# A change to a kernel

A Trainium2 kernel in raw Bass. Each change is traced through the code before it is run; then its result is given, and at the end why.

## The inputs

From the reference program:

~~~python
D_MODEL = 1024
BATCH = 1
SEQ = 512
DEPTH = 2
CTX_LEN = 256
GRID_W = 64
N_BRANCH = 4
BRANCH_W = D_MODEL // N_BRANCH
MLA_HEADS = 4
MLA_NOPE = 64
MLA_ROPE = 32
MLA_V = 64
MLA_Q_LORA = 256
MLA_KV_LORA = 128
ML_HEADS = 4
ML_DH = 64
ML_CONV = 3
ML_CHUNK = 64
GLA_HEADS = 4
GLA_DK = 32
GLA_DV = 64
GLA_RANK = 16
GLA_TAU = 16.0
GLA_CHUNK = 64
DIFF_HEADS = 4
DIFF_DQK = 32
DIFF_DV = 64
ROPE_DIM = 32
ROPE_BASE = 10000.0
Q_BLOCK = 128
N_EXPERTS = 16
EC_CAPACITY = 2
EXPERT_FF = 1408
NEG_BIG = -1e30
EPS = 1e-6
MLA_COLS = (MLA_Q_LORA, MLA_KV_LORA, MLA_ROPE)
ML_COLS = (2 * ML_HEADS * ML_DH, ML_HEADS * ML_DH, ML_HEADS * ML_DH, 2 * ML_HEADS, 2 * ML_HEADS)
GLA_COLS = (GLA_HEADS * GLA_DK, GLA_HEADS * GLA_DK, GLA_HEADS * GLA_DV, GLA_HEADS * GLA_DV, 2 * GLA_RANK)
DIFF_COLS = (DIFF_HEADS * 2 * DIFF_DQK, DIFF_HEADS * 2 * DIFF_DQK, DIFF_HEADS * DIFF_DV)
MIXER_COLS = (sum(MLA_COLS), sum(ML_COLS), sum(GLA_COLS), sum(DIFF_COLS))
N_IN = sum(MIXER_COLS)
~~~

The reference program's inputs, by name, type and shape:

~~~text
x: float32 [1, 512, 1024]
c: float32 [1, 1024]
ctx: float32 [1, 256, 1024]
c_ctx: float32 [1024]
w_ada: float32 [2, 1024, 6144]
b_ada: float32 [2, 6144]
g_mix_pre: float32 [2, 1024]
g_mix_post: float32 [2, 1024]
g_ffn_pre: float32 [2, 1024]
g_ffn_post: float32 [2, 1024]
w_in: float32 [2, 1024, 3024]
g_q_lat: float32 [2, 256]
w_uq: float32 [2, 256, 384]
g_kv_lat: float32 [2, 128]
w_ukv: float32 [2, 128, 512]
w_conv: float32 [2, 3, 512]
b_conv: float32 [2, 512]
b_igate: float32 [2, 2, 4]
b_fgate: float32 [2, 2, 4]
g_mlstm_out: float32 [2, 256]
w_alpha2: float32 [2, 2, 16, 128]
b_alpha: float32 [2, 2, 128]
g_gla_out: float32 [2, 256]
diff_lambda: float32 [2, 4, 32]
g_diff_out: float32 [2, 256]
w_branch: float32 [2, 4, 256, 1024]
w_gate: float32 [2, 1024, 4096]
b_gate: float32 [2, 4096]
w_out: float32 [2, 1024, 1024]
w_router: float32 [2, 1024, 16]
w_e_gate: float32 [2, 16, 1024, 1408]
w_e_up: float32 [2, 16, 1024, 1408]
w_e_down: float32 [2, 16, 1408, 1024]
~~~

## The kernel

This version passes the check below. Parts that the changes do not touch are left out, as marked.

~~~python
import math
from contextlib import ExitStack
import numpy as np
import concourse.bass as bass
from concourse import mybir
F32 = mybir.dt.float32
ALU = mybir.AluOpType
AF = mybir.ActivationFunctionType
AX = mybir.AxisListType
P = 128
D = 1024
KD = D // P
CTX, LAT = 256, 512
T = CTX + LAT
NT = T // P
# ... lines 16 to 19 left out
NF = FF // P
CAP_L, CAP_C = 2 * LAT // NE, 2 * CTX // NE
# ... lines 22 to 24 left out
SLOTS = 3
SLOT = KD * 512
# ... lines 27 to 46 left out
PK = {}
_at = 0
for _n, _w in _PACK:
    PK[_n] = (_at, _w)
    _at += _w
PACK_W = _at
_CONST = [("ident", 128), ("ones", 128), ("m_fwd", 128), ("m_bwd", 128), ("heads", 4), ("cos", 64), ("sin", 64),
          ("iota", 64), ("tokens", NT), ("resets", 768), ("rows", 1024), ("eps", 1), ("halves", 2), ("maps", 2)]
CO = {}
_at = 0
for _n, _w in _CONST:
    CO[_n] = (_at, _w)
    _at += _w
CONST_W = _at
def constants():
    c = np.zeros((P, CONST_W), np.float32)
    def put(name, a):
        s, w = CO[name]
        c[:a.shape[0], s:s + w] = a
    put("ident", np.eye(P, dtype=np.float32))
    put("ones", np.ones((P, P), np.float32))
    s, t = np.mgrid[0:P, 0:P]
    same = (s // 64) == (t // 64)
    put("m_fwd", (same & (s <= t)).astype(np.float32))
    put("m_bwd", (same & (s >= t)).astype(np.float32))
    put("heads", (np.arange(P)[:, None] // 32 == np.arange(4)[None]).astype(np.float32))
    tok = np.arange(LAT)
    pos = np.stack([tok // 64, tok % 64], -1).astype(np.float32)
    inv = (10000.0 ** (-np.arange(8, dtype=np.float32) / 8)).astype(np.float32)
    ang = (pos[..., None] * inv).astype(np.float32).reshape(4, P, 16)
    put("cos", np.cos(ang).transpose(1, 0, 2).reshape(P, 64))
    put("sin", np.sin(ang).transpose(1, 0, 2).reshape(P, 64))
    put("iota", np.broadcast_to(np.arange(1, 65, dtype=np.float32), (P, 64)))
    put("tokens", (np.arange(NT)[None] * P + np.arange(P)[:, None]).astype(np.float32))
    put("resets", np.broadcast_to((np.arange(T) % 64 != 0).astype(np.float32), (P, T)))
    rows = np.zeros((8, 8, P), np.float32)
    rows[np.arange(8), np.arange(8)] = 1
    put("rows", rows.reshape(8, 1024))
    put("eps", np.full((P, 1), EPS, np.float32))
    halves = np.zeros((64, 2), np.float32)
    halves[[0, 1, 32, 33], [0, 1, 0, 1]] = 1
    put("halves", halves)
    put("maps", (np.arange(P)[:, None] // 32 % 2 == np.arange(2)[None]).astype(np.float32))
    return c
class Order:
    def __init__(self, eng, sems, own):
        self.eng, self.sems, self.own = eng, sems, own
        self.n, self.k, self.per, self.e = {}, {}, {}, None
    def value(self, name, add):
# ... lines 96 to 106 left out
        self.e, self.per, self.k = e, per, {}
# ... lines 108 to 111 left out
def hybrid_layers(nc, I, out, stop=None):
    ctx = ExitStack()
    with ctx:
        def sb(name, cols):
            return ctx.enter_context(nc.sbuf_tensor(name, [P, cols], F32))
# ... lines 117 to 119 left out
        ring = sb("ring", SLOTS * SLOT)
# ... lines 121 to 136 left out
        psum = ctx.enter_context(nc.psum_tensor("psum", [P, 4096], F32))
        banks = [psum[:, i * 512:(i + 1) * 512] for i in range(8)]
        def cc(name):
            s, w = CO[name]
            return const[:, s:s + w]
# ... lines 142 to 144 left out
        ident, ones = cc("ident"), cc("ones")
        names = ["dve_order", "act_order", "pool_order", "a_done", "a_free", "d_done", "d_free", "x_free", "row_free", "pv_done",
# ... lines 147 to 153 left out
                 "rows_in", "rows_t", "xs", "gu", "silu", "hid", "hid_t", "hid_f", "ys", "ys_a", "ys_d", "scat", "put"] + [f"f_back{t}" for t in range(NT)]
        sems = {n: ctx.enter_context(nc.semaphore(n)) for n in names}
# ... lines 156 to 170 left out
        def slot(n, w=512, k=KD):
            s = (n % SLOTS) * SLOT
            return ring[:, s:s + k * w].rearrange("p (k n) -> p k n", k=k)
        def run(n, cols):
            s = (n % SLOTS) * SLOT
            return ring[:, s:s + cols]
# ... lines 177 to 179 left out
        marks = {}
        rings = {"a": [(0, tuple(range(8)))], "d": [(0, (3, 4, 5))], "g": [(0, (6, 7))], "t": [(0, (6, 7))]}
        def ring_bank(kind, n):
            start, of = [r for r in rings[kind] if r[0] <= n][-1]
            return banks[of[(n - start) % len(of)]]
        def score_bank(maps, i):
            at = (0, 6)[i % 2] if maps == 1 else 0
            return psum[:, at * 512:at * 512 + maps * T]
        def segs(L, queries=False):
            return [(CTX, LAT)] if (L == DEPTH - 1 and queries) else [(CTX, LAT), (0, CTX)]
        def qtiles(L):
            return list(range(CT if L == DEPTH - 1 else 0, NT))
        def chunks(L):
            return range(CTX if L == DEPTH - 1 else 0, T, 256)
# ... lines 194 to 216 left out
        def area(start, cols):
            assert start + cols <= WORK_W, (start, cols)
            return work[:, start:start + cols]
        def views(spec):
            at, d = 0, {}
            for n, w in spec:
                d[n] = area(at, w)
                at += w
# ... lines 225 to 259 left out
        gI, gF = area(13504, T), area(13504 + T, T)
        g_q, g_k = area(0, T), area(T, T)
        g_lg = area(2 * T, 2 * T).rearrange("p (d t) -> p d t", d=2)
        g_t1, g_t2 = area(4 * T, T), area(5 * T, T)
        g_a = area(6 * T, 2 * T).rearrange("p (d t) -> p d t", d=2)
        g_qd = area(6 * T, T)
        g_ki = area(7 * T, T)
        g_qm = area(8 * T, 4 * T).rearrange("p (h t) -> p h t", h=4)
        g_ke = area(12 * T, T)
        g_v = area(13 * T, NT * 256).rearrange("p (t c) -> p t c", t=NT)
        g_S = area(15 * T, 12 * 256).rearrange("p (c n) -> p c n", c=12)
        g_y = area(19 * T, NT * 256).rearrange("p (t c) -> p t c", t=NT)
        g_A = (area(21 * T, 512), g_t1[:, 0:512])
        g_sl = area(21 * T + 512, 256)
        g_sc = area(15 * T, NT * 256)
        d_q = area(17 * T, 4 * T).rearrange("p (m i t) -> p m i t", m=2, i=2)
        d_k = area(2 * T, 2 * T).rearrange("p (i t) -> p i t", i=2)
        d_v = area(4 * T, NT * 256).rearrange("p (t h c) -> p t h c", t=NT, h=4)
        d_y = area(6 * T, NT * 256).rearrange("p (t c) -> p t c", t=NT)
        d_sc = area(8 * T, NT * 256)
        d_tm = area(8 * T, NT * 512).rearrange("p (t c) -> p t c", t=NT)
        d_tmp = area(12 * T, 4 * 256)
        d_P = area(12 * T, 4 * T).rearrange("p (b m t) -> p b m t", b=2, m=2)
# ... lines 283 to 339 left out
        def _(pe):
# ... lines 341 to 349 left out
            def ring(kind, of):
                pe.wait_ge(sems[kind + "_free"], st[kind])
                rings[kind].append((st[kind], of))
# ... lines 353 to 374 left out
            def transpose_tiles(kind, src, tiles, rows=P):
                b = job(kind)
                for i, t in enumerate(tiles):
                    ins = pe.transpose(b[0:rows, i * P:(i + 1) * P], src(t), ident)
# ... lines 379 to 397 left out
            def ada_rows(q):
# ... lines 399 to 402 left out
                for k in range(KD):
                    at = 32 * (k % 2)
                    ins = pe.matmul(b[at:at + 32, :], s_sc[:, k, :], w[:, k, :], start=(k < 2), stop=(k >= KD - 2))
                ins.then_inc(sems["a_done"], 1)
                used(n)
            def ada_turn(q):
                pe.wait_ge(sems["mrow"], c.nth("mrow"))
                b = job("a")
                for m in range(4):
                    ins = pe.matmul(b[:, 2 * m:2 * m + 2], s_mrow[0:64, q % 2, m * P:(m + 1) * P], cc("halves")[0:64, :],
# ... lines 413 to 441 left out
            def mla(L):
# ... lines 443 to 450 left out
                def squares_of(rows, tiles):
                    b = job("a")
                    for t in tiles:
                        for i in rows:
                            ins = pe.matmul(b[:, t:t + 1], a_sq[:, i, t * P:(t + 1) * P], ones[:, 0:1],
                                            start=(i == rows[0]), stop=(i == rows[-1]))
# ... lines 457 to 465 left out
                def queries(t):
# ... lines 467 to 469 left out
                    ins.then_inc(sems["d_done"], 1)
# ... lines 471 to 476 left out
                ins.then_inc(sems["d_done"], 1)
# ... lines 478 to 490 left out
                ring("d", (3, 4))
                ring("a", (2, 5))
                attention(L, [(h, t) for h in range(4) for t in QT], 1,
                          lambda it, m: a_qT[0:96, it[0], it[1] * P:(it[1] + 1) * P],
                          lambda it, m, off, n: a_kT[0:96, it[0], off:off + n],
                          lambda it, b: a_P[:, b, :], a_PT, a_v)
                finish_transposes(a_y)
            def attention(L, items, maps, q, k, p, PT, v):
                def scores(i, it):
                    n = sum(n for _, n in key_pieces(it[1]))
                    if st["s"] >= groups:
                        pe.wait_ge(sems["s_free"], st["s"] - groups + 1)
                    st["s"] += 1
                    b = score_bank(maps, i)
                    for m in range(maps):
                        at = 0
                        while at < n:
                            ln = min(n - at, 512 - (m * T + at) % 512)
                            ins = pe.matmul(b[:, m * T + at:m * T + at + ln], q(it, m), k(it, m, at, ln), start=True, stop=True)
                            at += ln
                    ins.then_inc(sems["s_done"], 1)
                def turn(i, it):
                    pe.wait_ge(sems["att_p"], c.nth("att_p"))
                    if maps == 2:
                        pe.wait_ge(sems["att_a"], c.nth("att_a"))
                    keys = range(sum(n for _, n in key_pieces(it[1])) // P)
                    for first in range(0, len(keys), 4):
                        transpose_tiles("d", lambda t: p(it, i % 2)[:, t * P:(t + 1) * P], keys[first:first + 4])
                    marks[("T", L, maps, it)] = st["d"]
                def weigh(it):
                    pe.wait_ge(sems["d_free"], st["d"])
                    b = job("d")
                    keys = range(sum(n for _, n in key_pieces(it[1])) // P)
                    for t in keys:
                        ins = pe.matmul(b[:, 0:64], PT[:, t * P:(t + 1) * P], v[:, t, it[0], :],
                                        start=(t == 0), stop=(t == len(keys) - 1))
                    ins.then_inc(sems["d_done"], 1)
                pe.wait_ge(sems["s_free"], st["s"])
                groups = 3 - maps
                scores(0, items[0])
                if maps == 1:
                    scores(1, items[1])
                for i, it in enumerate(items):
                    if maps == 2:
                        if i + 1 < len(items):
                            scores(i + 1, items[i + 1])
                        turn(i, it)
                        merge_units(L, item_units(L, i))
                        weigh(it)
                        continue
                    turn(i, it)
                    if i + 2 < len(items):
                        scores(i + 2, items[i + 2])
                    weigh(it)
# ... lines 545 to 553 left out
                ring("a", (0, 1, 2))
                ring("d", (3, 4, 5))
            def mlstm(L):
# ... lines 557 to 569 left out
                ring("g", (0, 1, 2))
# ... lines 571 to 573 left out
                for part, src in enumerate((m_g, m_F)):
                    for d in range(2):
                        for t in range(NT):
                            at = part * 96 + (d * NT + t) * 8
                            ins = pe.transpose(b[:, at:at + 8], src[0:8, d, t * P:(t + 1) * P], ident[0:8, 0:8])
                ins.then_inc(sems["d_done"], 1)
                pe.wait_ge(sems["ml_qk"], c.nth("ml_qk"))
                quota = ml_quota(L)
                def products(h, j):
                    hp = (h % 2) * 64
                    for off, n in (QS if j < CT else QS[:1]):
                        b = job("d")
                        pe.matmul(b[:, 0:n], m_qk[hp:hp + 64, 2 + h // 2, j * P:(j + 1) * P],
                                       m_qk[hp:hp + 64, h // 2, off:off + n], start=True, stop=True).then_inc(sems["d_done"], 1)
                for h in range(4):
                    products(h, 0)
                    for j in range(NT):
# ... lines 591 to 599 left out
                        for d in range(2):
                            ts = ml_tiles(L, d, j)
                            for t in ts:
                                ins = pe.matmul(banks[6 + d][:, t * 65:t * 65 + 65], m_W[:, j % 2, d, t * P:(t + 1) * P],
                                                m_v[:, j, h, :], start=(j == 0 and t == ts[0]),
                                                stop=(j == ml_last(d, t)), skip_group_check=True)
# ... lines 606 to 609 left out
                ring("g", (6, 7))
            def gla(L):
# ... lines 612 to 634 left out
                ring("g", (6, 7, 0, 1, 2))
                for d in range(2):
# ... lines 637 to 641 left out
                    pe.wait_ge(sems["d_free"], st["d"])
                    for i in range(11):
# ... lines 644 to 646 left out
                        pe.matmul(b[:, 0:256], g_ke[r:r + 64, t * P:(t + 1) * P], g_v[r:r + 64, t, :],
                                       start=True, stop=True).then_inc(sems["d_done"], 1)
                        if i == 5:
                            merge_units(L, at_states // 2)
                    merge_units(L, at_states - at_states // 2)
                    stir("g", 8)
                    pe.wait_ge(sems["gl_state"], c.nth("gl_state"))
                    def scores(t):
                        b = job("d")
                        pe.matmul(b[:, :].rearrange("p (h c) -> p h c", h=4), g_ki[:, t * P:(t + 1) * P],
                                       g_qm[:, :, t * P:(t + 1) * P], start=True, stop=True).then_inc(sems["d_done"], 1)
                    scores(QT[0])
                    for i, t in enumerate(QT):
                        if i + 1 < len(QT):
                            scores(QT[i + 1])
                        merge_units(L, at_step[i])
                        pe.wait_ge(sems["gl_att"], c.nth("gl_att"))
                        b = job("d")
                        for r in range(2):
                            pe.matmul(b[r * 64:r * 64 + 64, 0:256], g_qd[:, t * P + r * 64:t * P + r * 64 + 64],
                                      g_S[:, 2 * t + r, :], start=True, stop=False, skip_group_check=True)
                        for h in range(4):
                            ins = pe.matmul(b[:, h * 64:h * 64 + 64], g_A[i % 2][:, h * P:(h + 1) * P],
                                            g_v[:, t, h * 64:h * 64 + 64], start=False, stop=True, skip_group_check=True)
                        ins.then_inc(sems["d_done"], 1)
# ... lines 672 to 674 left out
                ring("g", (6, 7))
            def diff(L):
# ... lines 677 to 690 left out
                for i in range(2):
                    for off, n in QS:
                        transpose_tiles("a", lambda t: d_tm[:, t, i * P:(i + 1) * P], seg_tiles(off, n))
                    for off, n in SEG:
                        transpose_tiles("a", lambda t: d_tm[:, t, 256 + i * P:256 + (i + 1) * P], seg_tiles(off, n))
                all_free("a")
                def q(it, m):
                    r = it[0] % 2 * 64
                    return d_q[r:r + 64, m, it[0] // 2, it[1] * P:(it[1] + 1) * P]
                def k(it, m, off, n):
                    r = it[0] % 2 * 64
                    return d_k[r:r + 64, it[0] // 2, off:off + n]
                attention(L, [(h, t) for h in range(4) for t in QT], 2, q, k, lambda it, b: d_P[:, b, 0, :], d_PT, d_v)
                merge_units(L, DF_END)
                finish_transposes(d_y)
            def merge(L):
                ring("g", (5, 6, 7))
                merge_units(L, MG_ROWS)
# ... lines 709 to 712 left out
                ring("d", (3, 4, 5))
# ... lines 714 to 723 left out
                def route(t):
# ... lines 725 to 729 left out
                    if t == QT[-1]:
                        ins.then_inc(sems["d_done"], 1)
# ... lines 732 to 757 left out
            def moe(L):
                pe.wait_ge(sems["aff"], c.nth("aff"))
                for off, n in QS:
# ... lines 761 to 763 left out
                    ins.then_inc(sems["d_done"], 1)
# ... lines 765 to 769 left out
                ins.then_inc(sems["d_done"], 1)
                stir("a", 4)
                pe.wait_ge(sems["a_free"], st["a"])
                pe.wait_ge(sems["d_free"], st["d"])
# ... lines 774 to 793 left out
                def expert(e, last):
# ... lines 795 to 815 left out
                    def turn_hidden(g):
# ... lines 817 to 819 left out
                        for j in range(2 if two else 0):
                            rows = P if 4 * g + 2 + j < NF else 64
# ... lines 822 to 824 left out
                    def down(i):
# ... lines 826 to 830 left out
                        for k in range(kk):
                            f = 4 * i + k
                            at = 4 * i + ((0, 2, 1, 3)[k] if two else k)
# ... lines 834 to 878 left out
            for L in range(DEPTH):
                SEG, QS, QT = segs(L), segs(L, True), qtiles(L)
# ... lines 881 to 905 left out
        def _(act):
            c = Order(act, sems, "act_order")
            st = {"unit": 0}
            def do(*a, **kw):
                c.seq(act.activation(*a, **kw))
            def copy(dst, src):
                c.seq(act.activation(dst, src, AF.Copy))
# ... lines 913 to 928 left out
            def gates(L, count):
                for _ in range(count):
# ... lines 931 to 936 left out
                    do(gb[:, n % 2, :], ring_bank("g", n - 1)[:, 0:256], AF.Tanh, scale=0.5, bias=pk("b_gate")[:, n_ * 8 + dt:n_ * 8 + dt + 1])
                    act.sem_inc(sems["gate"], 1)
            def square(src, t, junk):
                do(junk, src, AF.Square, accum_out=s_ssq[:, t:t + 1])
            def tile_root(t):
                root("ms", s_rt[:, t:t + 1], s_ms[:, t:t + 1], "rt")
            def evict_tile(t, s):
# ... lines 944 to 946 left out
                for k in range(4):
                    do(HT[:, k, t * P:(t + 1) * P], b[:, k * P:(k + 1) * P], AF.Identity,
                       scale=s_A[:, s, j, k:k + 1], bias=s_B[:, s, j, k:k + 1])
                act.sem_inc(sems["a_free"], 1)
            def root(need, dst, src, ready):
                act.wait_ge(sems[need], c.nth(need))
                do(dst, src, AF.Sqrt)
                act.sem_inc(sems[ready], 1)
            def norm_mod(L, s):
                for k in range(KD):
                    for off, n in SEG:
# ... lines 958 to 960 left out
                        do(HT[:, k, off:off + n], b[:, 0:n], AF.Identity, scale=s_A[:, s, j, k:k + 1], bias=s_B[:, s, j, k:k + 1])
                        act.sem_inc(sems["a_free"], 1)
            def softplus_parts(dst, src, need, ready):
                act.wait_ge(sems[need], c.nth(need))
                do(dst, src, AF.Abs)
                do(dst, dst, AF.Exp, scale=-1.0)
                do(dst, dst, AF.Ln, bias=ones[0:dst.shape[0], 0:1])
                act.sem_inc(sems[ready], 1)
            def mla(L):
                def latents(dst, sq, gain, off, n):
                    act.wait_ge(sems["a_done"], c.nth("a_done"))
                    b = bank()
                    do(sq[:, off:off + n], b[:, 0:n], AF.Square)
                    do(dst[:, off:off + n], b[:, 0:n], AF.Identity, scale=gain)
                    act.sem_inc(sems["a_free"], 1)
                def roots(i, tiles, width):
                    act.wait_ge(sems["a_done"], c.nth("a_done"))
                    b = bank()
                    do(s_lat[:, i, tiles[0]:tiles[-1] + 1], b[:, tiles[0]:tiles[-1] + 1], AF.Sqrt, scale=1.0 / width, bias=cc("eps"))
# ... lines 980 to 999 left out
                for t in range(NT):
                    act.wait_ge(sems["a_done"], c.nth("a_done"))
                    b = bank()[:, :].rearrange("p (h c) -> p h c", h=4)
                    do(a_ktm[:, t, :, 0:64], b[:, :, 0:64], AF.Copy, scale=s_lat[:, 1, t:t + 1])
                    do(a_v[:, t, :, :], b[:, :, 64:128], AF.Copy, scale=s_lat[:, 1, t:t + 1])
# ... lines 1005 to 1019 left out
            def softmax(L, items, maps, p, scale):
                for i, it in enumerate(items):
                    if maps == 1 and L == 0 and i >= 3:
                        ada_step(i - 3)
                    if i >= 2:
                        act.wait_ge(sems["d_done"], marks[("T", L, maps, items[i - 2])])
                    n = sum(n for _, n in key_pieces(it[1]))
                    b = score_bank(maps, i)
                    act.wait_ge(sems["att_max"], c.nth("att_max"))
                    for m in range(maps):
                        do(p(i % 2, m)[:, 0:n], b[:, m * T:m * T + n], AF.Exp, scale=scale,
                           bias=s_nb[:, i % 2, m:m + 1], accum_out=s_sum[:, i % 2, m:m + 1])
                    act.sem_inc(sems["s_free"], 1)
                    act.sem_inc(sems["att_p"], 1)
                    if maps == 2 and i >= 1:
                        gates(L, item_units(L, i - 1))
            def ada_step(i):
# ... lines 1037 to 1045 left out
            def mlstm(L):
                for i in range(4):
                    for off, n in (QS if i < 2 else SEG):
                        act.wait_ge(sems["a_done"], c.nth("a_done"))
                        b = bank()
                        at = 1 if off == 0 else 259
                        copy(m_raw[:, i, at:at + n], b[:, 0:n])
                        act.sem_inc(sems["a_free"], 1)
                act.sem_inc(sems["ml_raw"], 1)
                for t in range(NT):
# ... lines 1056 to 1058 left out
                    if t in QT:
                        do(YT[:, 1, t // 3, (t % 3) * 256:(t % 3) * 256 + 256], b[:, 256:512], AF.Sigmoid)
                    act.sem_inc(sems["a_free"], 1)
                act.wait_ge(sems["ml_conv"], c.nth("ml_conv"))
                do(m_qk[:, :, CTX:T], m_qk[:, :, CTX:T], AF.Silu)
                k0 = 0 if len(QS) == 2 else 2
                do(m_qk[:, k0:4, 0:CTX], m_qk[:, k0:4, 0:CTX], AF.Silu)
# ... lines 1066 to 1069 left out
                do(m_F[0:8, :, :], m_F[0:8, :, :], AF.Exp, scale=-1.0)
# ... lines 1071 to 1074 left out
                for h in range(4):
                    act.wait_ge(sems[f"ml_bc{h}"], c.nth(f"ml_bc{h}", 16))
                    for j in range(NT):
# ... lines 1078 to 1080 left out
                        for d in range(2):
                            for a, z in ml_runs(L, d, j):
                                do(m_W[:, j % 2, d, a:z], m_bc[h][:, d, a:z], AF.Exp, scale=-1.0,
# ... lines 1084 to 1089 left out
            def gla(L):
# ... lines 1091 to 1106 left out
                for t in range(NT):
# ... lines 1108 to 1110 left out
                    if t in QT:
                        do(YT[:, 0, t // 3, (t % 3) * 256:(t % 3) * 256 + 256], b[:, 256:512], AF.Silu)
                    act.sem_inc(sems["a_free"], 1)
                for d in range(2):
                    for off, n in SEG:
                        act.wait_ge(sems["a_done"], c.nth("a_done"))
                        b = bank()
                        do(g_lg[:, d, off:off + n], b[:, 0:n], AF.Identity, bias=pk("b_alpha")[:, d:d + 1])
                        act.sem_inc(sems["a_free"], 1)
                act.sem_inc(sems["gl_in"], 1)
                for d in range(2):
                    do((g_t1, g_t2)[d], g_lg[:, d, :], AF.Abs)
                    do((g_t1, g_t2)[d], (g_t1, g_t2)[d], AF.Exp, scale=-1.0)
                    do((g_t1, g_t2)[d], (g_t1, g_t2)[d], AF.Ln, bias=ones[:, 0:1])
                act.sem_inc(sems["gl_l"], 1)
                quota = gl_quota(L)
                for d in range(2):
                    gates(L, 2 * (d == 0))
                    act.wait_ge(sems["gl_g"], c.nth("gl_g"))
                    do(g_t1, g_t1, AF.Exp)
                    do(g_t2, g_lg[:, d, :], AF.Exp, scale=-1.0)
                    do(g_lg[:, d, :], g_lg[:, d, :], AF.Exp)
                    do(s_ge[:, d, :], s_ge[:, d, :], AF.Exp)
# ... lines 1134 to 1137 left out
            def diff(L):
                act.wait_ge(sems["lam_p"], c.nth("lam_p"))
                do(s_lam[:, 2:4], s_lam[:, 0:2], AF.Exp)
# ... lines 1141 to 1151 left out
                act.sem_inc(sems["mla_tm"], 1)
                gates(L, DF_GAP)
                for i in range(2):
                    for off, n in QS:
                        act.wait_ge(sems["a_done"], c.nth("a_done"))
                        b = bank()
                        for m in range(2):
                            do(d_q[:, m, i, off:off + n], b[:, 0:n], AF.Copy, scale=cc("maps")[:, m:m + 1])
                        act.sem_inc(sems["a_free"], 1)
                    for off, n in SEG:
                        act.wait_ge(sems["a_done"], c.nth("a_done"))
                        b = bank()
                        copy(d_k[:, i, off:off + n], b[:, 0:n])
                        act.sem_inc(sems["a_free"], 1)
                softmax(L, [(h, t) for h in range(4) for t in QT], 2, lambda b, m: d_P[:, b, m, :], 32 ** -0.5)
                finish(L, DF_END)
            def merge(L):
                gates(L, MG_ROWS)
                rows(o_row)
                gates(L, branch_units(L) - MG_ROWS)
                st["unit"] = 0
                for x, t in enumerate(QT):
                    for half in range(2):
                        act.wait_ge(sems["a_done"], c.nth("a_done"))
                        b = bank()
                        do(o_junk[:, 0:512], b[:, :], AF.Square, accum_out=s_ssq2[:, half, t:t + 1])
# ... lines 1178 to 1188 left out
            def rows(row):
# ... lines 1190 to 1196 left out
            def moe(L):
                act.wait_ge(sems["rt_max"], c.nth("rt_max"))
                do(e_aff[:, QT[0]:NT, :], e_aff[:, QT[0]:NT, :], AF.Exp)
                act.sem_inc(sems["rt_exp"], 1)
                cap = CAPS if len(QS) == 2 else CAP_L
                def hidden(g):
                    act.wait_ge(sems["gu"], c.nth("gu"))
                    n = EXP_W[2 * g]
                    if cap != 64:
                        m = (n // P) * cap
                        do(e_sg[:, g % 2, 0:m], banks[(0, 2, 0)[g]][:, 0:m], AF.Silu)
                    for rows, c0, c1 in parts(n, cap) if cap == 64 else ():
                        do(e_sg[0:rows, g % 2, c0:c1], banks[(0, 2, 0)[g]][0:rows, c0:c1], AF.Silu)
# ... lines 1210 to 1216 left out
                def expert():
# ... lines 1218 to 1227 left out
                    do(e_ys[0:cap, 0:512], banks[6][0:cap, :], AF.Copy, scale=s_sel[0:cap, 1:2])
# ... lines 1229 to 1236 left out
                rows(e_row)
# ... lines 1238 to 1255 left out
            for L in range(DEPTH):
                SEG, QS, QT = segs(L), segs(L, True), qtiles(L)
                act.wait_ge(sems["pack_in"], 16 * (L + 1))
                if L == 0:
                    act.wait_ge(sems["sc_zero"], 1)
                    do(s_sc[:, :, 0:2], s_cs, AF.Silu)
# ... lines 1262 to 1282 left out
        def _(dve):
            c = Order(dve, sems, "dve_order")
            st = {"unit": 0}
            S = c.seq
            def bank():
                return ring_bank("d", c.n["d_done"] - 1)
            def tt(o_, a, b, op):
                S(dve.tensor_tensor(o_, a, b, op))
            def ts(o_, a, s1, op0, s2=None, op1=None):
                if op1 is None:
                    S(dve.tensor_scalar(o_, a, s1, None, op0))
                else:
                    S(dve.tensor_scalar(o_, a, s1, s2, op0, op1))
            def copy(o_, a):
                S(dve.tensor_copy(o_, a))
            def stt(o_, a, s, b, op0, op1):
                S(dve.scalar_tensor_tensor(out=o_, in0=a, scalar=s, in1=b, op0=op0, op1=op1))
            def scan(o_, a, b, init, op0, op1):
                S(dve.tensor_tensor_scan(o_, a, b, init, op0, op1))
            def norm_all(xn, src):
# ... lines 1303 to 1306 left out
                S(dve.reciprocal(s_r, s_rt))
# ... lines 1308 to 1310 left out
            def factor(t):
# ... lines 1312 to 1314 left out
                S(dve.reciprocal(s_r[:, t:t + 1], s_rt[:, t:t + 1]))
# ... lines 1316 to 1320 left out
            def evict_half(t, s):
# ... lines 1322 to 1325 left out
                tt(h, ring_bank("t", n - 1)[:, :].rearrange("p (k c) -> p k c", k=4),
                   s_A[:, s, j, 4:KD].unsqueeze(2).to_broadcast([P, 4, P]), ALU.mult)
                tt(h, h, s_B[:, s, j, 4:KD].unsqueeze(2).to_broadcast([P, 4, P]), ALU.add)
# ... lines 1329 to 1350 left out
            def modulation(L, s, m0, m1):
                mod = s_mod[L]
                b_ada = pk("b_ada")[:, m0:m1].unsqueeze(2).to_broadcast([P, m1 - m0, 2])
# ... lines 1354 to 1362 left out
            def rope(x, t, groups, tmp):
                def tab(name):
                    if t is None:
                        return cc(name).rearrange("p (t a f) -> p t a f", t=groups, a=2)
                    v = cc(name)[:, (t - CT) * 16:(t - CT + 1) * 16].rearrange("p (a f) -> p a f", a=2)
                    return v.unsqueeze(1).to_broadcast([P, groups, 2, 8]) if groups > 1 else v
# ... lines 1369 to 1382 left out
                tt(x1, t4[0], t4[1], ALU.subtract)
                tt(x2, t4[2], t4[3], ALU.add)
            def attention(L, items, maps, p, PT, y, scale):
                def maxima(i, it):
                    n = sum(n for _, n in key_pieces(it[1]))
                    dve.wait_ge(sems["s_done"], c.nth("s_done"))
                    b = score_bank(maps, i).rearrange("p (m t) -> p m t", m=maps)
                    S(dve.tensor_reduce(s_mx[:, i % 2, 0:maps], b[:, :, 0:n], AX.X, ALU.max))
                    ts(s_nb[:, i % 2, 0:maps], s_mx[:, i % 2, 0:maps], -scale, ALU.mult)
                    dve.sem_inc(sems["att_max"], 1)
                def combine(i, it):
                    n = sum(n for _, n in key_pieces(it[1]))
                    dve.wait_ge(sems["att_p"], c.nth("att_p"))
                    S(dve.reciprocal(s_rs[:, i % 2, 0:maps], s_sum[:, i % 2, 0:maps]))
                    if maps == 2:
# ... lines 1398 to 1401 left out
                def turned(it):
                    n = sum(n for _, n in key_pieces(it[1]))
                    for at in range(0, n, 512):
                        ln = min(512, n - at)
                        dve.wait_ge(sems["d_done"], c.nth("d_done"))
                        b = bank()
                        copy(PT[:, at:at + ln], b[:, 0:ln])
                        dve.sem_inc(sems["d_free"], 1)
                def result(i, it):
                    dve.wait_ge(sems["d_done"], c.nth("d_done"))
                    b = bank()
                    o_ = y[:, it[1], it[0] * 64:it[0] * 64 + 64]
                    ts(o_, b[:, 0:64], s_rs[:, i % 2, 0:1], ALU.mult)
                    dve.sem_inc(sems["d_free"], 1)
                maxima(0, items[0])
                combine(0, items[0])
                for i, it in enumerate(items):
                    if i + 1 < len(items):
                        maxima(i + 1, items[i + 1])
                    turned(it)
                    if i + 1 < len(items):
                        combine(i + 1, items[i + 1])
                    result(i, it)
                    if maps == 2:
                        merged(L, item_units(L, i))
            def head_norm(y, sc):
# ... lines 1428 to 1432 left out
                S(dve.tensor_reduce(s_hs[:, 0, 0:n], sv, AX.X, ALU.add))
# ... lines 1434 to 1438 left out
                S(dve.reciprocal(s_hs[:, 3, 0:n], s_hs[:, 2, 0:n]))
                tt(yv, yv, s_hs[:, 3, 0:n].unsqueeze(2).to_broadcast([P, n, 64]), ALU.mult)
            def finish(L, br, y, gain, factor=1.0, units=0):
                dve.sem_inc(sems["y_ready"], 1)
                merged(L, units)
                for i in range(2):
                    for off, n in QS:
                        dve.wait_ge(sems["d_done"], c.nth("d_done"))
# ... lines 1447 to 1452 left out
                        dve.sem_inc(sems["d_free"], 1)
                dve.sem_inc(sems["branch_done"], 1)
            def mla(L):
                dve.wait_ge(sems["mla_r"], c.nth("mla_r"))
                S(dve.reciprocal(s_lat[:, 0, QT[0]:NT], s_lat[:, 0, QT[0]:NT]))
                def queries(t):
                    dve.wait_ge(sems["d_done"], c.nth("d_done"))
                    b = bank()
                    ts(a_qtm[:, t, :, :], b[:, 0:384].rearrange("p (h c) -> p h c", h=4), s_lat[:, 0, t:t + 1], ALU.mult)
                    dve.sem_inc(sems["d_free"], 1)
# ... lines 1463 to 1466 left out
                S(dve.reciprocal(s_lat[:, 1, :], s_lat[:, 1, :]))
                dve.sem_inc(sems["mla_n"], 1)
                queries(first[0])
                dve.wait_ge(sems["d_done"], c.nth("d_done"))
                b = bank()
                copy(a_kr, b[:, 0:NT * 32].rearrange("p (t c) -> p t c", t=NT))
                dve.sem_inc(sems["d_free"], 1)
                rope(a_kr[:, CT:NT, :], None, NT - CT, a_tmp)
                copy(a_ktm[:, :, :, 64:96], a_kr.unsqueeze(2).to_broadcast([P, NT, 4, 32]))
# ... lines 1476 to 1487 left out
            def mlstm(L):
                for at, w in ((0, 1), (257, 2), (771, 1)):
                    S(dve.memset(m_raw[:, :, at:at + w], 0.0))
                S(dve.memset(m_v[:, :, :, 64:65], 1.0))
                dve.wait_ge(sems["ml_raw"], c.nth("ml_raw"))
                wc = pk("w_conv").rearrange("p (i j) -> p i j", i=4)
                for i in range(4):
                    for off, n in (QS if i < 2 else SEG):
                        at = 0 if off == 0 else 258
                        tmp = m_tmp[:, 0:n]
                        ts(tmp, m_raw[:, i, at:at + n], wc[:, i, 0:1], ALU.mult, pk("b_conv")[:, i:i + 1], ALU.add)
                        stt(tmp, m_raw[:, i, at + 1:at + 1 + n], wc[:, i, 1:2], tmp, ALU.mult, ALU.add)
                        stt(m_qk[:, i, off:off + n], m_raw[:, i, at + 2:at + 2 + n], wc[:, i, 2:3], tmp, ALU.mult, ALU.add)
# ... lines 1501 to 1526 left out
                dve.wait_ge(sems["d_done"], c.nth("d_done"))
                b = bank()
                copy(m_gE, b[:, 0:192])
                dve.sem_inc(sems["d_free"], 1)
# ... lines 1531 to 1533 left out
                for h in range(4):
                    for j in range(NT):
                        qk = {}
                        for off, n in (QS if j < CT else QS[:1]):
                            dve.wait_ge(sems["d_done"], c.nth("d_done"))
# ... lines 1539 to 1549 left out
                            dve.sem_inc(sems["d_free"], 1)
# ... lines 1551 to 1555 left out
                    for d in range(2):
# ... lines 1557 to 1561 left out
                        S(dve.reciprocal(m_den[:, 1, 0:nq], m_den[:, 0, 0:nq]))
                        rb = m_den[:, 1, 0:nq].unsqueeze(2).to_broadcast([P, nq, 64])
# ... lines 1564 to 1573 left out
                gated(m_y, 1)
                finish(L, 1, m_y, pk("g_ml"), 1.0, ML_END)
            def gated(y, br):
                for t in QT:
                    tt(y[:, t, :], y[:, t, :], YT[:, br % 2, t // 3, (t % 3) * 256:(t % 3) * 256 + 256], ALU.mult)
            def gla(L):
                quota = gl_quota(L)
                S(dve.memset(g_qm, 0.0))
                dve.wait_ge(sems["gl_in"], c.nth("gl_in"))
                dve.wait_ge(sems["gl_l"], c.nth("gl_l"))
                for d in range(2):
                    x = g_lg[:, d, :]
                    ts(x, x, 0.0, ALU.min)
                    tt(x, x, (g_t1, g_t2)[d], ALU.subtract)
                    ts(x, x, 1.0 / 16, ALU.mult)
                merged(L, 2)
                for d in range(2):
# ... lines 1591 to 1593 left out
                    scan(o_, cc("resets"), xs_, 0.0, ALU.mult, ALU.add)
# ... lines 1595 to 1599 left out
                    tt(t1, s_ge[:, d, :].unsqueeze(2).to_broadcast([P, 12, 64]), xc, ALU.subtract)
                    dve.sem_inc(sems["gl_g"], 1)
                    at_start, at_states, at_step = quota[d]
                    dve.wait_ge(sems["gl_e"], c.nth("gl_e"))
                    q0 = QS[-1][0]
                    tt(g_t1, g_t1, g_k, ALU.mult)
                    tt(g_ki, g_t2, g_k, ALU.mult)
                    stt(g_qd[:, q0:T], g_q[:, q0:T], 32 ** -0.5, g_lg[:, d, q0:T], ALU.mult, ALU.mult)
                    for h in range(4):
                        copy(g_qm[32 * h:32 * h + 32, h, q0:T], g_qd[32 * h:32 * h + 32, q0:T])
                    dve.sem_inc(sems["gl_ops"], 1)
                    for off, n in SEG:
                        dve.wait_ge(sems["d_done"], c.nth("d_done"))
                        b = bank()
                        copy(g_ke[:, off:off + n], b[:, 0:n])
                        dve.sem_inc(sems["d_free"], 1)
                    merged(L, at_start - 2 * (d == 0))
                    heads = cc("heads").unsqueeze(2).to_broadcast([P, 4, 64])
                    S(dve.memset(g_S[:, gla_chunk(d, 0), :], 0.0))
                    for i in range(11):
                        a, z = gla_chunk(d, i), gla_chunk(d, i + 1)
                        dve.wait_ge(sems["d_done"], c.nth("d_done"))
                        b = bank()
                        tt(g_sl.rearrange("p (h c) -> p h c", h=4), b[:, 0:256].rearrange("p (h c) -> p h c", h=4), heads, ALU.mult)
                        dve.sem_inc(sems["d_free"], 1)
# ... lines 1625 to 1629 left out
                    mask = cc(("m_fwd", "m_bwd")[d]).unsqueeze(1).to_broadcast([P, 4, P])
                    def masked(i):
                        dve.wait_ge(sems["d_done"], c.nth("d_done"))
                        b = bank()
                        tt(g_A[i % 2].rearrange("p (h c) -> p h c", h=4), b[:, :].rearrange("p (h c) -> p h c", h=4), mask, ALU.mult)
                        dve.sem_inc(sems["d_free"], 1)
                        dve.sem_inc(sems["gl_att"], 1)
                    masked(0)
                    for i, t in enumerate(QT):
# ... lines 1639 to 1641 left out
                        dve.wait_ge(sems["d_done"], c.nth("d_done"))
# ... lines 1643 to 1647 left out
                        dve.sem_inc(sems["d_free"], 1)
# ... lines 1649 to 1651 left out
            def diff(L):
                lam0 = 0.8 - 0.6 * math.exp(-0.3 * L)
                lv = pk("lam")
                for i in range(2):
                    tt(s_l[:, 32 * i:32 * i + 32], lv[:, 64 * i:64 * i + 32], lv[:, 64 * i + 32:64 * i + 64], ALU.mult)
                    S(dve.tensor_reduce(s_lam[:, i:i + 1], s_l[:, 32 * i:32 * i + 32], AX.X, ALU.add))
# ... lines 1658 to 1685 left out
            def route(L):
                t0, nq = QT[0], len(QT)
                dve.wait_ge(sems["d_done"], c.nth("d_done"))
                b = bank()
                lg = b[:, t0 * NE:NT * NE].rearrange("p (t e) -> p t e", t=nq)
                S(dve.tensor_reduce(s_soft[:, 0, 0:nq], lg, AX.X, ALU.max))
                a = e_aff[:, t0:NT, :]
                tt(a, lg, s_soft[:, 0, 0:nq].unsqueeze(2).to_broadcast([P, nq, NE]), ALU.subtract)
                dve.sem_inc(sems["d_free"], 1)
                dve.sem_inc(sems["rt_max"], 1)
                dve.wait_ge(sems["rt_exp"], c.nth("rt_exp"))
                S(dve.tensor_reduce(s_soft[:, 0, 0:nq], a, AX.X, ALU.add))
                S(dve.reciprocal(s_soft[:, 1, 0:nq], s_soft[:, 0, 0:nq]))
                tt(a, a, s_soft[:, 1, 0:nq].unsqueeze(2).to_broadcast([P, nq, NE]), ALU.mult)
                dve.sem_inc(sems["aff"], 1)
                for off, n in QS:
                    dve.wait_ge(sems["d_done"], c.nth("d_done"))
                    b = bank()
                    copy(e_affT[0:NE, off:off + n], b[0:NE, 0:n])
                    dve.sem_inc(sems["d_free"], 1)
                for off, n in QS:
# ... lines 1707 to 1709 left out
                    for r in range(cap // 8):
                        S(dve.max(s_top[0:NE, r, :], wk))
# ... lines 1712 to 1725 left out
                dve.wait_ge(sems["d_done"], c.nth("d_done"))
                b = bank()
                copy(e_pos[:, t0:NT, :], b[:, t0 * NE:NT * NE].rearrange("p (t e) -> p t e", t=nq))
                dve.sem_inc(sems["d_free"], 1)
            def moe(L):
# ... lines 1731 to 1754 left out
                def tokens():
                    dve.wait_ge(sems["rows_t"], c.nth("rows_t"))
                    for off, n in QS:
                        j, at, cp = (0, 0, CAP_L) if off else (1, CAP_L, CAP_C)
# ... lines 1759 to 1779 left out
                def expert(e, last):
# ... lines 1781 to 1783 left out
                    dve.wait_ge(sems["put"], c.nth("put"))
# ... lines 1785 to 1831 left out
            for L in range(DEPTH):
                SEG, QS, QT = segs(L), segs(L, True), qtiles(L)
# ... lines 1834 to 1847 left out
        def _(pool):
            c = Order(pool, sems, "pool_order")
            def moe(L):
# ... lines 1851 to 1865 left out
                def scatter():
# ... lines 1867 to 1873 left out
                    pool.sem_inc(sems["put"], 1)
                if L == 0:
                    pool.sem_inc(sems["put"], 1)
# ... lines 1877 to 2012 left out
    runs = []
# ... lines 2014 to 2030 left out
def pack_layer(I, L):
    p = np.zeros((P, PACK_W), np.float32)
    def put(name, a):
        s, w = PK[name]
        p[:a.shape[0], s:s + w] = a
# ... lines 2036 to 2069 left out
def column_pieces(w):
    L, E, d, f = w.shape
    rows = w.reshape(L, E, d // P, P, f)
# ... lines 2073 to 2080 left out
    I = {k: np.ascontiguousarray(v) for k, v in inputs.items()}
# ... lines 2082 to 2097 left out
~~~

## The check

Each version is built for the chip and then run in the instruction-level simulator with its race detector on. The run must end, and the outputs must be finite and agree with the reference within bounds. A version can fail by a data race, a semaphore race, a deadlock, NaN or inf, wrong values, a read of memory that it has not written, or a refusal by the build. The simulator fills memory that was never written with NaN and refuses most reads of bytes that still belong to an earlier tile.

## Change 1, to the kernel above

~~~diff
--- before.py
+++ after.py
@@ -264,7 +264,6 @@
         g_a = area(6 * T, 2 * T).rearrange("p (d t) -> p d t", d=2)
         g_qd = area(6 * T, T)
         g_ki = area(7 * T, T)
-        g_qm = area(8 * T, 4 * T).rearrange("p (h t) -> p h t", h=4)
         g_ke = area(12 * T, T)
         g_v = area(13 * T, NT * 256).rearrange("p (t c) -> p t c", t=NT)
         g_S = area(15 * T, 12 * 256).rearrange("p (c n) -> p c n", c=12)
@@ -653,8 +652,11 @@
                     pe.wait_ge(sems["gl_state"], c.nth("gl_state"))
                     def scores(t):
                         b = job("d")
-                        pe.matmul(b[:, :].rearrange("p (h c) -> p h c", h=4), g_ki[:, t * P:(t + 1) * P],
-                                       g_qm[:, :, t * P:(t + 1) * P], start=True, stop=True).then_inc(sems["d_done"], 1)
+                        for h in range(4):
+                            r = slice(32 * h, 32 * h + 32)
+                            ins = pe.matmul(b[:, h * P:(h + 1) * P], g_ki[r, t * P:(t + 1) * P], g_qd[r, t * P:(t + 1) * P],
+                                            start=(h == 0), stop=True, skip_group_check=True)
+                        ins.then_inc(sems["d_done"], 1)
                     scores(QT[0])
                     for i, t in enumerate(QT):
                         if i + 1 < len(QT):
@@ -1578,7 +1580,6 @@
                     tt(y[:, t, :], y[:, t, :], YT[:, br % 2, t // 3, (t % 3) * 256:(t % 3) * 256 + 256], ALU.mult)
             def gla(L):
                 quota = gl_quota(L)
-                S(dve.memset(g_qm, 0.0))
                 dve.wait_ge(sems["gl_in"], c.nth("gl_in"))
                 dve.wait_ge(sems["gl_l"], c.nth("gl_l"))
                 for d in range(2):
@@ -1605,8 +1606,6 @@
                     tt(g_t1, g_t1, g_k, ALU.mult)
                     tt(g_ki, g_t2, g_k, ALU.mult)
                     stt(g_qd[:, q0:T], g_q[:, q0:T], 32 ** -0.5, g_lg[:, d, q0:T], ALU.mult, ALU.mult)
-                    for h in range(4):
-                        copy(g_qm[32 * h:32 * h + 32, h, q0:T], g_qd[32 * h:32 * h + 32, q0:T])
                     dve.sem_inc(sems["gl_ops"], 1)
                     for off, n in SEG:
                         dve.wait_ge(sems["d_done"], c.nth("d_done"))
~~~

### Trace

1. Hunks in order.
 - Hunk 1 drops the view `g_qm` (work columns 8T to 12T).
 - Hunk 2 replaces one matmul per query tile in PE `gla.scores`, contracting 128 partitions, with four that contract 32 partitions each. It reads `g_ki` and `g_qd`, writes one "d" job bank, and makes one `d_done` increment.
 - Hunk 3 drops the DVE memset of `g_qm`.
 - Hunk 4 drops the four copies into `g_qm` that preceded `gl_ops`.

2. Is `g_qm` still named anywhere printed? Its view, memset, copies and the old moving operand all go together. No printed wait belonged only to them: `gl_ops` keeps its increment, now after the `stt` into `g_qd`. The removed operations went through `S`, whose order counts are computed by `Order`; its body is left out. Nothing remaining in the printed code reads 8T to 12T during `gla`.

3. Are the new operands written in time? `g_ki[r, t*P:(t+1)*P]` comes from `tt(g_ki, g_t2, g_k, ALU.mult)`, all T columns. `g_qd` is written over `q0:T` with `q0 = QS[-1][0]`. In layer 0, q0=0 and QT is 0..5; in layer 1, q0=256 and QT is 2..5, so the first read column is 256. Both writes precede `gl_ops` and the later `gl_state`, for which PE waits before `scores`. The result matmul already reads `g_qd` in the same phase. No unwritten bytes are read.

4. Does direction d=1 overwrite `g_qd` while d=0 still reads it? DVE passes the last `d_done` of d=0 before moving on, and that increment sits on a later matmul than every d=0 score. The skill's TensorE page has matmuls completing in program order. Ordered.

5. Do the shapes and values agree? For h=0 the stationary is partitions 0:32 by 128 columns, the moving operand 32 by 128, and the output `b[:, 0:128]`. For h=1 the rows are 32:64 and the output 128:256; for h=3 the rows are 96:128 and the output 384:512. That is exactly one 2 KiB bank. The old masked operand was zero outside the 32 rows of head h, so the sums are the same. The row starts 0, 32, 64 and 96 are the positions the TensorE page allows.

6. Do the accumulate flags hold? h=0 has `start=(h == 0)` true and clears the bank's bits over all four quadrants, since the output has 128 partitions. It sets only columns 0:128. h=1..3 have start false but find clear bits in their own columns, so they overwrite. No stale sum enters.

7. Does one increment cover four matmuls? `ins` is the h=3 matmul after the loop, so `d_done` rises once per tile as before. Matmuls complete in order, so DVE `masked(i)` sees all four heads. Counts for `d_done` and `d_free` stay equal.

8. May the four matmuls themselves touch one bank together? Their row positions 0, 32, 64 and 96 make four different row tiles. Each writes all 128 partitions of the same bank `b`, in disjoint columns, with no wait between them. The skill's PSUM page says different row tiles cannot access one PSUM bank at the same time and that software must synchronise them. It reports an error at four or more fp32 columns; here there are 128. Its TensorE page shows matmuls on distinct row groups starting about 4 ns apart, hence overlapping. Completion in program order does not separate the writes while they stream. Disjoint columns do not help, because the collision is by bank and quadrant.

9. Do neighbouring patterns escape this? The state matmuls use `g_ke[r:r + 64...]`, but each has its own job bank, one of the three of the "d" ring, and a bank comes round again only behind a wait on `d_free`. The result's `r` loop splits output partitions, which is column tiling with K=128. Diff attention uses the same row half for both maps through a masked `d_q`. So nothing printed relies on several row tiles sharing a bank, and the removed `g_qm` was the same zero-masking device.

10. First trip: d=0, L=0, `scores(QT[0])` with t=0. The h=0 and h=1 matmuls, rows 0:32 and 32:64, meet in one "d" bank. This recurs on every tile and direction. Values, counts and initialisation close, leaving an unordered bank conflict between TensorE writes. The forecast is that the race check reports it; the remaining doubt is whether the simulator models row-tile overlap for these fp32 matmuls.

Verdict before the run: it fails with a data race (chance of passing: 29 in 100).

### Result

The version failed with a data race.

~~~text
PsumBankConflict: PSUM bank conflict (core 0): PE WRITE(psum) and the earlier PE WRITE(psum) both use PSUM bank 3, partitions 0-31, and nothing orders them: the earlier instruction is PE instruction #1560 and engine PE is only synchronized with PE instructions through #1541. PSUM collision: two Tensor Engine matmuls from different row tiles (stationary operands at SBUF partitions 0 and 32, tiling mode 32x128) write the same PSUM bank quadrant (partitions 0-127 and 0-127) without ordering. The PE array runs different row tiles of one tiling mode concurrently; on trn2 this is NRT error 1004 (PSUM_COLLISION) at 4 or more fp32 columns per matmul and silently wrong sums at 1-2 columns.
Prior Instruction I-2055 :  PE Matmult wait:S[d_free]>=123 out=[dt.float32@psum_set+1536:[[4096, 128], [1, 128]]] in=[dt.float32@work_set+4608:[[16896, 32], [1, 128]], dt.float32@work_set+5376:[[16896, 32], [1, 128]]] start_tensor_calc=True stop_tensor_calc=True tile_size=(32, 128) tile_position=(0, 0) 
Current Instruction I-2056 :  PE Matmult out=[dt.float32@psum_set+1664:[[4096, 128], [1, 128]]] in=[dt.float32@work_set+545280:[[16896, 32], [1, 128]], dt.float32@work_set+546048:[[16896, 32], [1, 128]]] start_tensor_calc=False stop_tensor_calc=True tile_size=(32, 128) tile_position=(32, 0) 
~~~

## Trying a fix

Step 8 found this fault. Instructions I-2055 and I-2056 are heads h=0 and h=1, at tile positions (0, 0) and (32, 0), both writing bank 3. A repair can make each head wait for the preceding head's completion, while retaining the four 32-partition contractions.

~~~diff
--- before.py
+++ after.py
@@ -144,5 +144,5 @@
             return packs[:, s:s + w]
         ident, ones = cc("ident"), cc("ones")
-        names = ["dve_order", "act_order", "pool_order", "a_done", "a_free", "d_done", "d_free", "x_free", "row_free", "pv_done",
+        names = ["dve_order", "act_order", "pool_order", "gl_row_tile", "a_done", "a_free", "d_done", "d_free", "x_free", "row_free", "pv_done",
                  "g_done", "g_free", "s_done", "s_free", "t_done", "t_free", "wbr0", "wbr1", "x_saved", "x_back", "ml_stored", "ml_bc0", "ml_bc1", "ml_bc2", "ml_bc3",
                  "const_in", "pack_in", "x_in", "w_in0", "w_in1", "w_in2", "out_done", "x_new", "amod",
@@ -654,4 +654,7 @@
                         b = job("d")
                         for h in range(4):
+                            if h:
+                                ins.then_inc(sems["gl_row_tile"], 1)
+                                pe.wait_ge(sems["gl_row_tile"], c.nth("gl_row_tile"))
                             r = slice(32 * h, 32 * h + 32)
                             ins = pe.matmul(b[:, h * P:(h + 1) * P], g_ki[r, t * P:(t + 1) * P], g_qd[r, t * P:(t + 1) * P],
~~~

The matmuls of heads 0, 1 and 2 each raise gl_row_tile, and the next head waits for that count, so no two row tiles write the bank together. Each increment follows the previous wait; the last head keeps the sole d_done. No other engine is involved, so no cross-engine deadlock is added. The small risks are the left-out body of Order, the semaphore total and an ordering that the removed copies supplied. Chance of passing: 90 in 100.

The patched version passed the check.

The pass confirms that a wait on gl_row_tile between heads orders the row tiles and that the counts close; the patched version was not run on a chip. The patch cures the fault and keeps the four 32-partition contractions without `g_qm`. It gives up any overlap between the heads. The wait is not the only repair: a job bank per head is another place to mend, but `masked` would then have to take four jobs. The forecast rightly flagged `Order` as left out.

## Why change 1 failed

The rule is in the message and the Trainium skill's PSUM page: TensorE writes from different row tiles of one tiling mode may not meet in one bank quadrant, and software must order them. Before the change, one instruction contracted all 128 partitions, with zeros outside each head's rows, so there was no pair to collide. A chip would be harmed too: at 128 fp32 columns per matmul, both sources give error 1004.

The trace in hindsight. The forecast was right, and step 8 decided it. Step 10 then placed the first meeting at heads 0 and 1 of tile 0 in layer 0. The printed addresses agree with that: 4608 is 6 × 768 (`g_qd`) and 5376 is 7 × 768 (`g_ki`), both at column 0, while layer 1 starts at tile 2.

Steps 2 and 3 leaned on left-out lines: the body of `Order`, and the increment of `gl_state`. Step 9's "each has its own job bank" also rests on left-out lines in the state loop.

Step 10's open doubt, whether the simulator models row-tile overlap for these fp32 matmuls, is settled: it does. The patched version passed with the values, flags and operands of steps 3, 5 and 6 unchanged, so the check found no second fault behind the conflict.

To carry over. When one full-height matmul is split into several with shorter contractions, check each operand's start partition: different row tiles of one tiling mode writing the same PSUM bank and quadrant need an ordering, even with disjoint columns and a single issuing engine.
